# A change to a kernel

A Trainium2 kernel in raw Bass. Each change is traced through the code before it is run; then its result is given, and at the end why.

## The inputs

From the reference program:

~~~python
D_MODEL = 2048
BATCH = 1
SEQ = 256
DEPTH = 2
D_MIX = D_MODEL
RET_HEADS = 4
RET_DIM = D_MIX // 4
RET_HEAD_DIM = RET_DIM // RET_HEADS
RET_CHUNK = 128
ROPE_BASE = 10000.0
HG_HEADS = 4
HG_DIM = D_MIX // 4
HG_HEAD_DIM = HG_DIM // HG_HEADS
HG_CHUNK = 64
M_DIM = D_MIX - RET_DIM - HG_DIM
M_HEAD_DIM = 64
M_HEADS = M_DIM // M_HEAD_DIM
M_GROUPS = 2
M_STATE = 128
M_CONV = 4
M_CHUNK = 128
M_CONV_DIM = M_DIM + 2 * M_GROUPS * M_STATE
D_FF = 4 * D_MODEL
DEEPNORM_ALPHA = (2 * DEPTH) ** 0.25
DEEPNORM_BETA = (8 * DEPTH) ** -0.25
LN_EPS = 1e-5
RMS_EPS = 1e-6
N_ADA = 6
IN_SPLITS = (RET_DIM, RET_DIM, RET_DIM, RET_DIM,
             HG_DIM, HG_DIM, HG_DIM, HG_DIM,
             M_DIM, M_CONV_DIM, M_HEADS)
IN_COLS = 4 * RET_DIM + 4 * HG_DIM + M_DIM + M_CONV_DIM + M_HEADS
kernel_name = "hymba_style_ret_hgrn2_ssd_deepnorm_adaln"
_drawn_inputs = setup_inputs
def setup_inputs(seed: int = 0) -> dict:
    key = jax.random.key(seed)
    ks = jax.random.split(key, 20)
    f32 = jnp.float32
    nrm = lambda k, shp, s: jax.random.normal(k, shp, f32) * s
    dt0 = jnp.exp(jax.random.uniform(ks[12], (DEPTH, M_HEADS), f32, math.log(1e-3), math.log(1e-1)))
    return {
        "x": nrm(ks[0], (BATCH, SEQ, D_MODEL), 1.0),
        "c": nrm(ks[1], (BATCH, D_MODEL), 1.0),
        "positions": jnp.tile(jnp.arange(SEQ, dtype=jnp.int32)[None], (BATCH, 1)),
        "lb_logits": nrm(ks[2], (DEPTH, HG_DIM), 0.1),
        "w_in": nrm(ks[3], (DEPTH, D_MODEL, IN_COLS), D_MODEL ** -0.5),
        "w_out": nrm(ks[4], (DEPTH, D_MIX, D_MODEL), D_MIX ** -0.5 * DEEPNORM_BETA),
        "w_ada": nrm(ks[5], (DEPTH, D_MODEL, N_ADA * D_MODEL), 0.3 * D_MODEL ** -0.5),
        "b_ada": nrm(ks[6], (DEPTH, N_ADA * D_MODEL), 0.02),
        "ln_g": 1.0 + nrm(ks[7], (DEPTH, 2, D_MODEL), 0.02),
        "ln_b": nrm(ks[8], (DEPTH, 2, D_MODEL), 0.02),
        "hg_norm_w": 1.0 + nrm(ks[9], (DEPTH, HG_DIM), 0.02),
        "m_conv_w": nrm(ks[10], (DEPTH, M_CONV, M_CONV_DIM), M_CONV ** -0.5),
        "m_conv_b": nrm(ks[11], (DEPTH, M_CONV_DIM), 0.02),
        "m_dt_bias": dt0 + jnp.log(-jnp.expm1(-dt0)),
        "m_a_log": jnp.log(jax.random.uniform(ks[13], (DEPTH, M_HEADS), f32, 1.0, 16.0)),
        "m_d": 1.0 + nrm(ks[14], (DEPTH, M_HEADS), 0.02),
        "m_norm_w": 1.0 + nrm(ks[15], (DEPTH, M_DIM), 0.02),
        "w1": nrm(ks[16], (DEPTH, D_MODEL, D_FF), D_MODEL ** -0.5),
        "w2": nrm(ks[17], (DEPTH, D_FF, D_MODEL), D_FF ** -0.5 * DEEPNORM_BETA),
    }
def setup_inputs(seed=0):
    import zlib
    import numpy as np
    out = dict(_drawn_inputs(seed))
    spreads = {}
    factors = {'lb_logits': 5.962, 'hg_norm_w': 8.0, 'm_conv_b': 5.687, 'm_d': 8.0, 'm_norm_w': 7.327}
    for name, (base, spread) in spreads.items():
        noise = np.random.default_rng([zlib.crc32(name.encode()), seed]).standard_normal(out[name].shape)
        drawn = base * np.exp(spread * noise) if base else spread * noise
        out[name] = __import__('jax').numpy.asarray(drawn.astype(out[name].dtype))
    for name, factor in factors.items():
        out[name] = (out[name] * factor).astype(out[name].dtype)
    return out
~~~

## The kernel

This version passes the check below. Parts that the changes do not touch are left out, as marked.

~~~python
import math
from contextlib import ExitStack
import numpy as np
import concourse.bass as bass
from concourse import mybir
ALU = mybir.AluOpType
ACT = mybir.ActivationFunctionType
AX = mybir.AxisListType
F32 = mybir.dt.float32
F32R = mybir.dt.float32r
BF16 = mybir.dt.bfloat16
I32 = mybir.dt.int32
ds = bass.ds
P = 128
D = 2048
SEQ = 256
DEPTH = 2
KT = D // P
DFF = 4 * D
IN_COLS = 6672
UW = 1024
# ... lines 22 to 28 stand in the diff
POOL_END = FF0 * KT - 8
BY_POOL = [[n for n in range(7, POOL_END) if n % 4 == 3 or (n % 4 == 1 and n // KT in (2, 3, 4, 7))],
           [n for n in range(2 * KT, 5 * KT) if n % 4 == 3 or (n % 4 == 1 and n // KT in (3, 4))]]
# ... lines 32 to 47 stand in the diff
C1 = 6.28125
C2 = 0.001934814453125
C3 = TWO_PI - C1 - C2
MAGIC = 1.5 * 2.0 ** 23
K_ID, K_ML, K_TRI, K_DG = 0, 128, 128 + 9 * 128, 128 + 9 * 128 + 384
K_KEEP = K_DG + 1024
# ... lines 54 to 60 stand in the diff
    k = np.zeros((P, K_ALL), np.float32)
    k[:, K_ID:K_ID + P] = np.eye(P)
# ... lines 63 to 81 left out
def hybrid_trunk(nc, x, c, positions, lb_logits, w_in, w_out, w_ada, b_ada, ln_g, ln_b, hg_norm_w,
                 m_conv_w, m_conv_b, m_dt_bias, m_a_log, m_d, m_norm_w, w1, w2, consts, out):
    with ExitStack() as ctx:
        place = {"at": (nc.sbuf_base + 63) // 64 * 64}
        def sb(name, shape, dt=F32, at=None):
            size = int(np.prod(shape[1:])) * (2 if dt == BF16 else 4)
            if at is None:
                at = place["at"]
                place["at"] += (size + 31) // 32 * 32
            t = nc.alloc_sbuf_tensor_at(name, shape, dt, offset=at)
            return t
# ... lines 93 to 105 left out
        ACC = sb("ACC", [P, UW])
        K = sb("K", [P, K_KEEP])
# ... lines 108 to 111 left out
        ADA = sb("ADA", [P, DEPTH * 96])
# ... lines 113 to 115 left out
        MD = sb("MD", [P, DEPTH * 16])
        DTB = sb("DTB", [16, DEPTH])
# ... lines 118 to 127 stand in the diff
        cCB = sb("cCB", [P, 12])
        cCW = sb("cCW", [P, 4, 12])
# ... lines 130 to 149 left out
        def W(name, kb, shape, dt=F32):
            return sb(name, shape, dt, at=w_at + kb * KB)
# ... lines 152 to 155 left out
        V = W("V", 20, [P, 2, 512])
        SG = W("SG", 24, [P, 2, 512])
# ... lines 158 to 179 left out
        RSG = W("RSG", 12, [P, 2, 512])
# ... lines 181 to 183 left out
        RO = W("RO", 28, [P, 2, 512])
        ZS = W("ZS", 20, [P, 2, 1024])
        JUNK = W("JUNK", 16, [P, 8, P])
        TX = W("TX", 0, [P, 4, SEQ])
# ... lines 188 to 195 stand in the diff
        PACC = [[ACC, W("ACC2", 24, [P, UW])], [W("ACC3", 28, [P, UW]), W("ACC4", 4, [P, UW])]]
        RAW2 = sb("RAW2", [P, PRO_SLOTS - RAW_SLOTS, UW], at=t2h_at)
        ST = W("ST", 0, [P, 3, P])
        LMs = W("LMs", 8, [P, 1024])
        FREQ = W("FREQ", 12, [P, 64])
# ... lines 201 to 210 left out
        class Signal:
            def __init__(self, name, per=0, first=0):
                self.sem = ctx.enter_context(nc.semaphore(name))
                self.per, self.first = per, first
            def at(self, layer, count):
                return self.first + layer * self.per + count
# ... lines 217 to 221 left out
        unit_done = Signal("unit_done", NUNIT, W_SLOTS)
        set_free = Signal("set_free", 7)
        ada_in = [Signal(f"ada_in{i}", 16 * 96) for i in range(2)]
        ada_mac = Signal("ada_mac", 192, 64 + 2)
        ada_sum = Signal("ada_sum", 12, 4)
        ada_cols = Signal("ada_cols", 12, 4)
# ... lines 228 to 233 left out
        t2_T = Signal("t2_T", 3)
        t2_hi = Signal("t2_hi", 16)
        t2_ready = Signal("t2_ready", 16)
# ... lines 237 to 245 left out
        hg_e = Signal("hg_e", 8)
# ... lines 247 to 278 left out
        m_sq = Signal("m_sq", 1)
# ... lines 280 to 284 left out
        r_sm = Signal("r_sm", 4)
# ... lines 286 to 294 stand in the diff
        ln_norm = Signal("ln_norm", 6)
        ln_mul = Signal("ln_mul", 6)
        ff_relu = Signal("ff_relu", 32)
        ff_sq = Signal("ff_sq", 32)
# ... lines 299 to 329 left out
        x_r = x.rearrange("b (r p) n -> p (b r) n", p=P)
# ... lines 331 to 350 stand in the diff
            return a + 1 + 2
# ... lines 352 to 370 left out
        def bc(ap, shape):
            return ap.broadcast_to(shape)
        block = ctx.enter_context(nc.Block())
        @block.sync
        def _(sp):
            def ada_load(a):
# ... lines 377 to 383 stand in the diff
                if layer == 0 and n < RAW_SLOTS:
                    sp.wait_ge(ada_mac.sem, 2 + 64 - PRO_SLOTS + n + 1)
                else:
                    sp.wait_ge(unit_done.sem, unit_done.at(layer, n + 1) - RAW_SLOTS)
                w = src.shape[1]
                sp.dma_start(RAW[:, slot, 0:w], src).then_inc(raw_in[slot].sem, 16)
            for a in range(64):
                if a >= PRO_SLOTS:
                    sp.wait_ge(ada_mac.sem, a - PRO_SLOTS + 3)
                dst, arrived = pro_slot(a)
# ... lines 394 to 423 left out
        def _(pool):
# ... lines 425 to 429 left out
            pool.memset(SSQ[:, :], 1.0).then_inc(ada_mac.sem, 2)
# ... lines 431 to 439 left out
            def add_y(layer, k, half):
                for b in range(4):
                    r, col = b // 2, half * UW + (b % 2) * 512
                    pool.wait_ge(gated.sem, gated.at(layer, k + b + 1))
                    xc = X[:, r, col:col + 512]
                    pool.tensor_tensor(xc, xc, Y4[:, b, :], ALU.add).then_inc(x_add.sem, 1)
            def last_add(layer, k):
                for c in range(2):
                    pool.wait_ge(gated.sem, gated.at(layer, k + c + 1))
                    xc = X[:, 1, UW + c * 512:UW + (c + 1) * 512]
                    pool.tensor_tensor(xc, xc, Y4[:, 2 + c, :], ALU.add).then_inc(x_last.sem, 1)
            def load_ln(layer, s):
                pool.dma_start(LNG[:, :], ln_g_r[ds(layer * 2 + s, 1), :].squeeze(0).partition_broadcast(P)
# ... lines 453 to 458 stand in the diff
                        pool.wait_ge(x_ready.sem, x_ready.at(layer, 4 * s + 1))
                    pool.wait_ge(ln_mul.sem, ln_mul.at(layer, 3 * s + ch))
                    xc = X[:, :, ch * 512:(ch + 1) * 512]
                    pool.tensor_tensor(xc, xc, bc(LNB[:, ch * 512:(ch + 1) * 512].unsqueeze(1), [P, 2, 512]),
                                       ALU.add).then_inc(x_ready.sem, 1)
            for layer in range(DEPTH):
                link.start(layer)
                for p in range(FF0):
                    for kt in range(KT):
# ... lines 468 to 470 left out
                        if p in (2, 3) and kt in HG_X1:
# ... lines 472 to 477 left out
                            pool.tensor_tensor(E2[:, i % 2, 0:7, :], E2[:, i % 2, 0:7, :],
                                               bc(kk.unsqueeze(1), [P, 7, P]), ALU.mult).then_inc(hg_ek.sem, 1)
# ... lines 480 to 505 left out
                        if at in ((5, 4), (5, 8)):
                            r = kt // 4 - 1
                            if r == 0:
                                pool.wait_ge(set_free.sem, set_free.at(layer, 5))
# ... lines 510 to 517 left out
                            pool.tensor_tensor(qh[:, :, 0, :], ah[:, :, 0, :], bh[:, :, 1, :], ALU.subtract)
                            ins = pool.tensor_tensor(qh[:, :, 1, :], bh[:, :, 0, :], ah[:, :, 1, :], ALU.add)
                            if r == 0:
                                link(ins)
                            else:
# ... lines 523 to 535 stand in the diff
                        if by_pool(layer, n + AHEAD):
# ... lines 537 to 539 left out
                            pool.tensor_tensor(WL[:, k, 0:w], RAW[:, k, 0:w],
# ... lines 541 to 546 stand in the diff
                for ch in range(4):
# ... lines 548 to 557 left out
        def _(act):
# ... lines 559 to 611 left out
            def t2_chunk(layer, which, p, banks, kt0, count0, weights=None):
                act.wait_ge(t2_T.sem, t2_T.at(layer, which))
                for i, b in enumerate(banks):
                    kt, k = kt0 + 2 * i, count0 + 2 * i
                    if k >= 6:
                        act.wait_ge(t2_ready.sem, t2_ready.at(layer, k - 2))
# ... lines 618 to 622 left out
            def layer_norm_rows(layer, s, then=None):
                rsqrt(layer, 4 + s, 2)
                act.wait_ge(rs_out.sem, rs_out.at(layer, 4 + s))
                for ch in range(1, 4):
                    for r in range(2):
                        xc = X[:, r, ch * 512:(ch + 1) * 512]
                        ins = act.activation(xc, xc, ACT.Identity, bias=NMR[:, r:r + 1], scale=RR[:, r:r + 1])
# ... lines 630 to 640 stand in the diff
                if p == 0:
                    act.activation(QT[:, 0:2, :], bank(0, 0)[:, :], ACT.Copy)
                    act.activation(QT[:, 2:4, :], bank(0, 1)[:, :], ACT.Copy)
                    act.activation(EQ[:, 0:4, :], bank(0, 2)[:, :], ACT.Sigmoid)
                    ins = act.activation(EQ[:, 4:8, :], bank(0, 3)[:, :], ACT.Sigmoid)
                elif p in (1, 5):
                    val, gate = (V, SG) if p == 1 else (RVv, RSG)
# ... lines 648 to 658 left out
                elif p == 4:
                    act.wait_ge(t2_ready.sem, t2_ready.at(layer, 4))
# ... lines 661 to 682 left out
            for layer in range(DEPTH):
                link.start(layer)
                h_chunk(layer, 0, 0)
                for p in range(FF0):
                    for kt in range(KT):
# ... lines 688 to 766 left out
                        if at == (6, 4):
# ... lines 768 to 771 left out
                            act.activation(RKT[:, 2:4, :], work(6, 3)[:, :], ACT.Copy).then_inc(r_Te.sem, 1)
# ... lines 773 to 783 left out
                        if at == (7, 3):
# ... lines 785 to 788 left out
                            ins.then_inc(m_sq.sem, 1)
# ... lines 790 to 798 stand in the diff
                for g in range(GROUPS):
                    def relu_square(s, b):
                        k, kt = g * 8 + 4 * s + b, 8 * s + 2 * b
                        if b == 0:
                            act.wait_ge(unit_done.sem, unit_done.at(layer, KT * (FF0 + g * 4 + s + 1)))
                            act.wait_ge(x_add.sem, x_add.at(layer, 8 + g * 8))
                        if s or b >= 2:
                            act.wait_ge(ff_sq.sem, ff_sq.at(layer, k - 1))
                        act.activation(R[:, b % 2, :], bank(FF0 + s, b)[:, :], ACT.Relu).then_inc(ff_relu.sem, 1)
                        act.wait_ge(ff_relu.sem, ff_relu.at(layer, k + 1))
                        act.activation(T2h[:, kt:kt + 2, :], R[:, b % 2, :], ACT.Square).then_inc(ff_hi.sem, 1)
                    for m in range(4 * KT):
# ... lines 811 to 815 left out
                        if s == 0 and kt in (3, 7, 11):
                            if g < 1:
# ... lines 818 to 831 stand in the diff
        def _(dve):
            link = Order(dve, order["dve"])
            tt, ts, stt = dve.tensor_tensor, dve.tensor_scalar, dve.scalar_tensor_tensor
            def ada_mul(a):
# ... lines 836 to 838 left out
                if k == 0:
                    dve.wait_ge(ada_sum.sem, q)
                    ins = ts(ACC[:, :], w, CT[:, 0:1], None, ALU.mult)
                else:
                    dve.wait_ge(ada_mac.sem, ada_added(a - 1))
                    ins = stt(ACC[:, :], w, CT[:, k:k + 1], ACC[:, :], ALU.mult, ALU.add)
                ins.then_inc(ada_mac.sem, 1)
# ... lines 846 to 855 stand in the diff
                    ins = ts(ANG[:, r, :], FREQ[:, :], POSF[:, r:r + 1], None, ALU.mult)
                dve.wait_ge(pro_pt.sem, 1)
                lb0, lb1 = PT[:, T_LB:T_LB + 4], PT[:, T_LB + 4:T_LB + 8]
                link(tt(LMX[:, :], lb0, lb1, ALU.max))
                tt(LX[:, 0:4], lb0, LMX[:, :], ALU.subtract)
                tt(LX[:, 4:8], lb1, LMX[:, :], ALU.subtract).then_inc(pro_dve.sem, 1)
# ... lines 862 to 865 left out
                ts(ANG[:, :, :], ANG[:, :, :], 3.1415925, -3.1415925, ALU.min, ALU.max).then_inc(pro_dve.sem, 1)
# ... lines 867 to 933 left out
            def layer_norm_rows(layer, s, stats, units=(), then=None):
# ... lines 935 to 938 left out
                ts(RV[:, 0:2], MV[:, :, 1], LN_EPS, None, ALU.add).then_inc(rs_in.sem, 1)
# ... lines 940 to 945 left out
                stt(NMR[:, :], MV[:, :, 0], -1.0, RR[:, 0:2], ALU.mult, ALU.mult).then_inc(rs_out.sem, 1)
# ... lines 947 to 950 left out
                for ch in range(1, 4):
                    dve.wait_ge(ln_norm.sem, ln_norm.at(layer, 3 * s + ch))
                    xc = X[:, :, ch * 512:(ch + 1) * 512]
                    tt(xc, xc, bc(LNG[:, ch * 512:(ch + 1) * 512].unsqueeze(1), [P, 2, 512]), ALU.mult
                       ).then_inc(ln_mul.sem, 1)
                    if ch == 1 and then:
# ... lines 957 to 973 stand in the diff
                        col = UW + c * 512
                        tt(Y4[:, 2 * r + c, :], bank(p, 2 * r + c)[:, :], GB[:, col:col + 512], ALU.mult
                           ).then_inc(gated.sem, 1)
                for c in range(2):
                    xc = X[:, 0, UW + c * 512:UW + c * 512 + 512]
                    dve.wait_ge(gated.sem, gated.at(layer, k + c + 3))
                    tt(xc, xc, Y4[:, c, :], ALU.add).then_inc(x_add.sem, 2)
            def sub_layer_cols(layer, s):
# ... lines 982 to 992 stand in the diff
                    sh = 3 - tap
                    ins = stt(dst[:, j, sh:SEQ], src[:, j, 0:SEQ - sh], cCW[:, tap, t:t + 1], dst[:, j, sh:SEQ],
                              ALU.mult, ALU.add)
# ... lines 996 to 999 left out
            def hg_mask(layer, i, p):
# ... lines 1001 to 1008 left out
                dve.tensor_reduce(SM[:, :], MS[:, :, :].rearrange("p l i -> p i l"), AX.X, ALU.add
                                  ).then_inc(hg_sm.sem, 1)
            for n in range(W_SLOTS):
                lo_split(0, n)
# ... lines 1013 to 1019 stand in the diff
                dve.tensor_copy(cMNW[:, :], PT[:, ds(layer * 8 + T_MNW, 8)])
                dve.tensor_copy(cCW[:, :, :], PT[:, ds(layer * 48 + T_CW, 48)])
                dve.tensor_copy(cLB[:, :], LBT[:, ds(layer * 4, 4)])
                dve.tensor_copy(cOML[:, :], OML[:, ds(layer * 4, 4)])
                dve.tensor_copy(cMD[:, :], MD[:, ds(layer * 16, 16)])
# ... lines 1025 to 1027 left out
                for p in range(FF0):
                    for kt in range(KT):
# ... lines 1030 to 1032 left out
                            lo_split(layer, n + AHEAD)
                        if p == 0 and kt in (3, 7, 11):
# ... lines 1035 to 1041 stand in the diff
                                fh = EQ[:, 2 * h:2 * h + 2, :]
                                ts(fh, fh, cOML[:, h:h + 1], cLB[:, h:h + 1], ALU.mult, ALU.add
                                   ).then_inc(hg_f.sem, 1)
                            dve.wait_ge(hg_f.sem, hg_f.at(layer, 4))
                            ts(KTt[:, :, :], EQ[:, :, :], -1.0, 1.0, ALU.mult, ALU.add).then_inc(hg_k.sem, 1)
                        if p in (2, 3) and kt in HG_X1:
                            i = (p - 2) * 4 + HG_X1.index(kt)
                            h, t = divmod(i, 2)
                            dve.wait_ge(hg_e.sem, hg_e.at(layer, i + 1))
# ... lines 1051 to 1063 left out
                        if at == (4, 4):
                            dve.wait_ge(set_free.sem, set_free.at(layer, 4))
# ... lines 1066 to 1118 left out
                        if at == (7, 2):
                            dve.wait_ge(set_free.sem, set_free.at(layer, 7))
# ... lines 1121 to 1124 left out
                        if at == (7, 3):
                            dve.wait_ge(m_sq.sem, m_sq.at(layer, 1))
                            rms(layer, 3, 4, 512)
                            dve.wait_ge(rs_out.sem, rs_out.at(layer, 3))
                            for b in range(4):
                                xs = XS[:, b // 2, (b % 2) * 512:(b % 2 + 1) * 512]
                                ins = ts(xs, xs, RR[:, b:b + 1], None, ALU.mult)
# ... lines 1132 to 1147 stand in the diff
                    for m in range(4 * KT):
                        s, kt = divmod(m, KT)
                        n = FF0 * KT + g * 64 + m
                        if (g or m + AHEAD >= W_SLOTS) and n + AHEAD < NUNIT:
                            lo_split(layer, n + AHEAD)
                        if s == 0 and kt in (3, 7, 11):
                            if g < 1:
# ... lines 1155 to 1161 stand in the diff
                            b = kt - 1
                            dve.wait_ge(ff_relu.sem, ff_relu.at(layer, g * 8 + 4 * (s - 1) + b + 1))
                            if s == 2 or b >= 2:
                                dve.wait_ge(ff_ready.sem, ff_ready.at(layer, g * 8 + 4 * (s - 1) + b - 1))
                            stt(SQ[:, b % 2, :], bank(FF0 + s - 1, b)[:, :], 0.0, R[:, b % 2, :], ALU.max, ALU.mult
                                ).then_inc(ff_sq.sem, 1)
                        if s in (1, 2) and 2 <= kt <= 5:
                            b = kt - 2
                            dve.wait_ge(ff_hi.sem, ff_hi.at(layer, g * 8 + 4 * (s - 1) + b + 1))
                            dve.wait_ge(ff_sq.sem, ff_sq.at(layer, g * 8 + 4 * (s - 1) + b + 1))
                            t = 8 * (s - 1) + 2 * b
                            tt(T2l[:, t:t + 2, :], SQ[:, b % 2, :].rearrange("p (a b) -> p a b", a=2),
# ... lines 1174 to 1194 stand in the diff
                        lo_split(layer + 1, n)
                link.end("dve")
        @block.tensor
        def _(pe):
            mm, tr = pe.matmul, pe.transpose
            def ada_sums(mac_count, bank_ap):
                pe.wait_ge(ada_mac.sem, mac_count)
# ... lines 1202 to 1207 stand in the diff
            ins.then_inc(pro_T.sem, 1)
            for q in range(4):
                if q:
                    pe.wait_ge(ada_cols.sem, q)
                else:
                    pe.wait_ge(pro_in.sem, 16 * 7)
                pe.wait_ge(ada_mac.sem, 16 * (q + 1) + 2)
# ... lines 1215 to 1222 left out
                ins.then_inc(ada_sum.sem, 1)
            pe.wait_ge(ada_cols.sem, 4)
# ... lines 1225 to 1235 left out
            def unit(layer, n, m, p, kt, left, kind, first, last):
# ... lines 1237 to 1246 left out
                else:
                    tiles = 4 if kind == "bc" else 8
                    for j in range(tiles):
                        dst = bank(p, j // 2)[:, (j % 2) * SEQ:(j % 2 + 1) * SEQ]
# ... lines 1251 to 1270 left out
            def hg_scores(layer, i, p):
# ... lines 1272 to 1279 left out
                if t == 1:
                    if i in HG_EARLY:
                        pe.wait_ge(hg_e.sem, hg_e.at(layer, i + 2))
# ... lines 1283 to 1285 left out
            def hg_output(layer, i, p):
# ... lines 1287 to 1291 left out
                if t == 1:
                    pe.wait_ge(hg_sx.sem, hg_sx.at(layer, (i + 1) // 2))
                    ins = mm(o, SX[:, :], V[:, 0, cols], start=False, stop=True)
                ins.then_inc(hg_o.sem, 1)
            def rows_to_t2(src, bank_of, n):
                for j in range(n):
                    for r in range(2):
# ... lines 1299 to 1311 stand in the diff
                    if p == 1:
                        pe.wait_ge(hT_hi.sem, hT_hi.at(layer, 16))
                    if p >= 2:
                        pe.wait_ge(set_free.sem, set_free.at(layer, p - 1))
# ... lines 1316 to 1321 left out
                    if p == 5:
                        pe.wait_ge(m_sm.sem, m_sm.at(layer, 2))
# ... lines 1324 to 1339 stand in the diff
                            pe.wait_ge(hT_ready.sem, hT_ready.at(layer, kt + 1))
# ... lines 1341 to 1346 left out
                        if p in (2, 3) and kt in HG_X:
# ... lines 1348 to 1350 left out
                            if i in (0, 4):
                                pe.wait_ge(set_free.sem, set_free.at(layer, p))
# ... lines 1353 to 1355 left out
                        if at in HG_O:
                            if at == (4, 4):
                                pe.wait_ge(set_free.sem, set_free.at(layer, 4))
# ... lines 1359 to 1371 left out
                        if at == (4, 11):
                            pe.wait_ge(xs_rows.sem, xs_rows.at(layer, 2))
                            pe.wait_ge(dt_cum.sem, dt_cum.at(layer, 1))
                            for r in range(2):
                                for w, src in enumerate((DTT, CUM)):
                                    c0 = (2 * r + w) * 16
# ... lines 1378 to 1380 left out
                        if at in ((4, 12), (4, 13)):
# ... lines 1382 to 1386 left out
                            b_ = work(4, 3 if gr == 0 else 0)
# ... lines 1388 to 1417 left out
                        if at == (6, 3):
                            pe.wait_ge(set_free.sem, set_free.at(layer, 6))
                            pe.wait_ge(r_rot.sem, r_rot.at(layer, 1))
                            for w in range(2):
                                for h in range(4):
                                    for t in range(2):
                                        c0 = w * 512 + h * P
# ... lines 1425 to 1447 left out
                        if at == (7, 8):
# ... lines 1449 to 1456 stand in the diff
                        else:
# ... lines 1458 to 1482 stand in the diff
                                pe.wait_ge(ff_sq.sem, ff_sq.at(layer, g * 8 + 4 * (s - 1)))
# ... lines 1484 to 1488 left out
                        if s == 0:
# ... lines 1490 to 1517 stand in the diff
    import concourse.bacc as _bacc
# ... lines 1519 to 1522 left out
    for name in _INS + ["consts"]:
        a = constants() if name == "consts" else np.ascontiguousarray(inputs[name])
        arrays[f"in_{name}"] = a
        args.append(nc.dram_tensor(f"in_{name}", a.shape, mybir.dt.from_np(a.dtype), kind="ExternalInput").ap())
    args.append(nc.dram_tensor("out_0", (1, SEQ, D), F32, kind="ExternalOutput").ap())
# ... lines 1528 to 1530 left out
~~~

## The check

Each version is built for the chip and then run in the instruction-level simulator with its race detector on. The run must end, and the outputs must be finite and agree with the reference within bounds. A version can fail by a data race, a semaphore race, a deadlock, NaN or inf, wrong values, a read of memory that it has not written, or a refusal by the build. The simulator fills memory that was never written with NaN and refuses most reads of bytes that still belong to an earlier tile. The race detector takes semaphore waits and drains, with what follows from them, as order. Queue order serves between TensorE's matmuls and transposes, except in the row-tile case below; on another engine it does not order a compute instruction's write after an earlier compute instruction's read, whatever the distance. It also counts as data races, when nothing orders them, two engines on one PSUM bank and 32-partition quadrant, reads included; two matmuls from different row tiles of one tiling mode into one bank and quadrant; and two Pool instructions in which different Q7 cores both read or both write the same 16 partitions, the cores being counted from each operand's start partition. A wait on an engine's compute instruction covers its earlier compute instructions. Most reads of SBUF or PSUM bytes last written under another tensor's name are refused, padding included.

## Change 1, to the kernel above

~~~diff
--- before.py
+++ after.py
@@ -22,7 +22,7 @@
 RAW_SLOTS, W_SLOTS = 10, 6
 PRO_SLOTS = 16
 AHEAD = 4
-ADA_LAG = 4
+ADA_LAG = 6
 NPASS = 25
 NUNIT = NPASS * KT
 FF0 = 9
@@ -32,16 +32,18 @@
 GROUPS = 4
 ALPHA = (2 * DEPTH) ** 0.25
 LN_EPS, RMS_EPS = 1e-5, 1e-6
-ADA_PLAN = [[(4, 0, 20), (5, 24, 44), (6, 48, 68), (7, 72, 92), (8, 96, 116), (9, 120, 140),
-             (10, 144, 166), (11, 166, 185), (12, 185, 204), (13, 208, 230), (14, 230, 249), (15, 249, 268),
-             (16, 272, 300), (17, 304, 332), (18, 336, 364), (19, 368, 396)],
-            [(20, 0, 20), (21, 22, 44), (22, 84, 116), (23, 117, 140)]]
+ADA_SEQ = [0, 1, 2, 3, 6, 7, 8, 9, 4, 5, 10, 11, 12, 13, 14, 15, 18, 19, 20, 21, 16, 17, 22, 23]
+ADA_POS = {q: s for s, q in enumerate(ADA_SEQ)}
+ADA_PLAN = [[(6, 0, 18), (7, 19, 34), (8, 35, 50), (9, 75, 92), (4, 93, 114), (5, 115, 137),
+             (10, 144, 168), (11, 169, 195), (12, 196, 218), (13, 219, 248), (14, 249, 266),
+             (15, 267, 294), (18, 295, 315), (19, 316, 342), (20, 343, 364), (21, 365, 392)],
+            [(16, 84, 114), (17, 115, 137), (22, 144, 168), (23, 169, 195)]]
 ADA_AT = [{}, {}]
 ADA_DUE = [{due: q for q, _, due in plan} for plan in ADA_PLAN]
 for plan, at_ in zip(ADA_PLAN, ADA_AT):
     for q_, n0, due in plan:
         for k_ in range(16):
-            at_.setdefault(n0 + k_ * (due - n0) // 16, []).append(16 * q_ + k_)
+            at_.setdefault(n0 + k_ * (due - n0) // 16, []).append(16 * ADA_POS[q_] + k_)
 COL0 = [2048, 3072, 5120, 6144, 0, 1024, 4096]
 OUT_ORDER = [4, 5, 6, 7, 0, 1, 2, 3] + list(range(8, 16))
 TWO_PI = 2 * math.pi
@@ -54,7 +56,7 @@
 K_LM, K_FREQ = K_KEEP, K_KEEP + 1024
 K_ALL = K_FREQ + 64
 T_C, T_HGW, T_CB, T_MNW, T_CW, T_LB = 192, 208, 216, 240, 256, 352
-LINKS = {"act": 0, "dve": 65, "pool": 7}
+LINKS = {"act": 0, "dve": 59, "pool": 7}
 def constants():
     t = np.arange(P)[:, None]
     r = np.arange(P)[None, :]
@@ -118,10 +120,6 @@
         NA = sb("NA", [16, DEPTH])
         SC = sb("SC", [P, 2, KT])
         SH = sb("SH", [P, 2, KT])
-        GC = sb("GC", [P, KT])
-        GCh = sb("GCh", [P, KT], F32R)
-        GCl = sb("GCl", [P, KT], F32R)
-        IDR = sb("IDR", [P, P], F32R)
         cLB = sb("cLB", [P, 4])
         cOML = sb("cOML", [P, 4])
         cHGW = sb("cHGW", [P, 4])
@@ -188,8 +186,8 @@
         TM = {1: W("TM1", 20, [P, 4, SEQ]), 2: W("TM2", 8, [P, 4, SEQ])}
         TM[3] = TM[2]
         HJ = W("HJ", 0, [P, P])
-        GB = W("GB", 8, [P, D])
-        LNG = W("LNG", 16, [P, D])
+        LNG = W("LNG", 8, [P, D])
+        GB = W("GB", 16, [P, D])
         LNB = W("LNB", 24, [P, D])
         Y4 = W("Y4", 0, [P, 4, 512])
         R, SQ = Y4[:, 0:2, :], Y4[:, 2:4, :]
@@ -286,9 +284,7 @@
         r_o = Signal("r_o", 1)
         r_oe = Signal("r_oe", 1)
         r_rows = Signal("r_rows", 1)
-        g_cols = Signal("g_cols", 3)
-        g_bc = Signal("g_bc", 3)
-        g_ready = Signal("g_ready", 3)
+        gb_in = [Signal(f"gb_in{i}", 32) for i in range(2)]
         gated = Signal("gated", 40)
         x_add = Signal("x_add", 40)
         ln_gb_in = Signal("ln_gb_in", 64)
@@ -331,20 +327,25 @@
         out_r = out.rearrange("b (r p) n -> p (b r) n", p=P)
         ident = K[:, K_ID:K_ID + P]
         ones = K[:, K_TRI + P:K_TRI + P + 1]
+        ones_all = K[:, K_TRI + P:K_TRI + 2 * P]
         HG_X, HG_X1, HG_S, HG_M = [2, 5, 8, 11], [3, 6, 9, 12], [6, 9, 12, 15], [7, 10, 13, 15]
         HG_O = [(2, 8), (2, 11), (2, 14), (3, 4), (3, 8), (3, 11), (3, 14), (4, 4)]
         CONV = [(3, 4), (3, 5), (3, 7), (3, 8), (3, 10), (3, 11), (3, 13), (3, 14)]
         HG_EARLY = (1, 5)
         M_CUM, M_ARG = [3, 4, 5, 6, 7, 8, 10, 11], [4, 5, 6, 7, 8, 9, 11, 12]
         M_MUL, M_Y = [5, 6, 7, 8, 9, 10, 12, 13], [6, 7, 8, 9, 11, 12, 13, 14]
-        def ada_bank(p):
-            return 1 if p < 4 else 3
+        def ada_bank(n):
+            return 1 if n < 2 * KT else 3
         def width(p):
             return 528 if p == 3 else UW
         def bank(p, b):
             return PB[4 * (p % 2) + b]
         def work(p, b):
             return PB[4 * (1 - p % 2) + b]
+        def is_gate(q):
+            return q % 12 // 2 in (2, 5)
+        def cols_at(layer, q):
+            return ADA_POS[12 * layer + q] + 1
         def ada_arrived(a):
             return ada_in[a % 2].sem, 16 * ((a - 64) // 2 + 1)
         def ada_added(a):
@@ -377,7 +378,7 @@
                 q, k = divmod(a, 16)
                 if a >= 64 + 2:
                     sp.wait_ge(ada_mac.sem, ada_added(a - 2))
-                row, col = q // 12 * D + k * P, q % 12 * UW
+                row, col = ADA_SEQ[q] // 12 * D + k * P, ADA_SEQ[q] % 12 * UW
                 sp.dma_start(ADR[:, a % 2, :], w_ada_r[row:row + P, col:col + UW]).then_inc(ada_in[a % 2].sem, 16)
             def raw_load(layer, n, src):
                 slot = raw_slot(layer, n)
@@ -453,6 +454,10 @@
                                ).then_inc(ln_gb_in.sem, 16)
                 pool.dma_start(LNB[:, :], ln_b_r[ds(layer * 2 + s, 1), :].squeeze(0).partition_broadcast(P)
                                ).then_inc(ln_gb_in.sem, 16)
+            def load_gate_bias(layer, s, half):
+                pool.dma_start(GB[:, half * UW:(half + 1) * UW],
+                               b_ada[ds(layer, 1), (2 + 3 * s) * D + half * UW:(2 + 3 * s) * D + (half + 1) * UW
+                                     ].squeeze(0).partition_broadcast(P)).then_inc(gb_in[half].sem, 16)
             def ln_add(layer, s):
                 for ch in range(1, 4):
                     if ch == 1:
@@ -523,13 +528,17 @@
                                 ins.then_inc(r_rot.sem, 1)
                         if at == (6, 10):
                             pool.wait_ge(r_oe.sem, r_oe.at(layer, 1))
+                            load_gate_bias(layer, 0, 0)
                             link(pool.tensor_tensor(RO[:, :, :], RO[:, :, :], RSG[:, :, :], ALU.mult))
                             pool.wait_ge(rs_out.sem, rs_out.at(layer, 2))
                             ro8 = RO[:, :, :].rearrange("p t (h d) -> p (t h) d", d=P)
                             pool.tensor_tensor(ro8, ro8, bc(RR[:, 0:8].unsqueeze(2), [P, 8, P]), ALU.mult
                                                ).then_inc(r_rows.sem, 1)
-                        if at == (7, 10):
-                            pool.wait_ge(t2_T.sem, t2_T.at(layer, 3))
+                        if at == (7, 5):
+                            pool.wait_ge(m_sq.sem, m_sq.at(layer, 1))
+                            load_gate_bias(layer, 0, 1)
+                        if at == (7, 12):
+                            pool.wait_ge(t2_ready.sem, t2_ready.at(layer, 16))
                             load_ln(layer, 0)
                         if at == (8, 2):
                             add_y(layer, 0, 0)
@@ -541,6 +550,9 @@
                                                WH[:, wh_slot(layer, m), 0:w].bitcast(F32), ALU.subtract
                                                ).then_inc(lo_pool.sem, 1)
                 last_add(layer, 4)
+                pool.wait_ge(gated.sem, gated.at(layer, 8))
+                for half in range(2):
+                    load_gate_bias(layer, 1, half)
                 ln_add(layer, 0)
                 pool.wait_ge(x_ready.sem, x_ready.at(layer, 4))
                 load_ln(layer, 1)
@@ -630,11 +642,6 @@
                     ins.then_inc(ln_norm.sem, 1)
                     if ch == 1 and then:
                         then()
-            def gate_rows(layer, k, p, parts):
-                act.wait_ge(g_bc.sem, g_bc.at(layer, k))
-                for i, b in enumerate(parts):
-                    ins = act.activation(GB[:, b * 512:(b + 1) * 512], work(p, i)[:, :], ACT.Copy)
-                ins.then_inc(g_ready.sem, 1)
             def evacuate(layer, p):
                 act.wait_ge(unit_done.sem, unit_done.at(layer, KT * (p + 1)))
                 halves = [(r, h) for r in range(2) for h in range(2)]
@@ -790,9 +797,6 @@
                             rsqrt(layer, 3, 4)
                         if at == (7, 9):
                             t2_chunk(layer, 3, 7, (0, 1, 2, 3), 8, 8, cMNW)
-                        if at == (7, 13):
-                            act.wait_ge(t2_ready.sem, t2_ready.at(layer, 16))
-                            gate_rows(layer, 1, 7, range(4))
                 for n in range(FF0 * KT + AHEAD, FF0 * KT + W_SLOTS):
                     hi_split(layer, n)
                 layer_norm_rows(layer, 0, lambda: h_chunk(layer, 1, 0))
@@ -818,14 +822,9 @@
                                 h_chunk(layer, 1, (kt + 1) // 4)
                         if s in (1, 2) and 1 <= kt <= 4:
                             relu_square(s - 1, kt - 1)
-                        if m == 39:
-                            if g < 1:
-                                gate_rows(layer, 2, FF0 + s, (0, 1))
                     if g == GROUPS - 1 and layer < DEPTH - 1:
                         for n in range(W_SLOTS):
                             hi_split(layer + 1, n)
-                    if g < 1:
-                        gate_rows(layer, 3, FF0 + 3, (2, 3))
                 layer_norm_rows(layer, 1)
                 link.end("act")
         @block.vector
@@ -846,10 +845,22 @@
             def ada_out(sum_count, col, bank_ap):
                 dve.wait_ge(ada_sum.sem, sum_count)
                 tt(ADA[:, ds(col, 8)], bank_ap[:, 0:8], PT[:, ds(col, 8)], ALU.add).then_inc(ada_cols.sem, 1)
+            def gate_out(q, p):
+                layer, s, half = q // 12, q % 12 // 6, q % 2
+                dve.wait_ge(ada_sum.sem, ADA_POS[q] + 1)
+                dve.wait_ge(gb_in[half].sem, gb_in[half].at(layer, 16 * (s + 1)))
+                for h in range(2):
+                    gb = GB[:, half * UW + h * 512:half * UW + (h + 1) * 512]
+                    ins = stt(gb, work(p, 2 + h)[:, :], 1.0, gb, ALU.add, ALU.add)
+                ins.then_inc(ada_cols.sem, 1)
+            def conditioning_out(q, p, b):
+                if is_gate(q):
+                    gate_out(q, p)
+                else:
+                    ada_out(ADA_POS[q] + 1, q * 8, work(p, b))
             def tables():
                 dve.wait_ge(pro_in.sem, 16 * 7)
                 dve.wait_ge(pro_st.sem, 16 * 9)
-                dve.tensor_copy(IDR[:, :], K[:, 0:P])
                 dve.tensor_copy(LM[:, :], LMs[:, :])
                 link(dve.tensor_copy(POSF[:, :], POSI[:, :]))
                 for r in range(2):
@@ -957,17 +968,17 @@
                         then()
                         for n in units:
                             lo_split(layer, n)
-            def gate_y(layer, p, k, half, passes, ready):
+            def gate_y(layer, p, k, half, passes, gate):
                 dve.wait_ge(unit_done.sem, passes)
-                dve.wait_ge(g_ready.sem, g_ready.at(layer, ready))
+                dve.wait_ge(ada_cols.sem, cols_at(layer, gate))
                 if k:
                     dve.wait_ge(x_add.sem, x_add.at(layer, k))
                 for b in range(4):
                     col = half * UW + (b % 2) * 512
                     tt(Y4[:, b, :], bank(p, b)[:, :], GB[:, col:col + 512], ALU.mult).then_inc(gated.sem, 1)
-            def last_gate_y(layer, p, k, passes, ready):
+            def last_gate_y(layer, p, k, passes, gate):
                 dve.wait_ge(unit_done.sem, passes)
-                dve.wait_ge(g_ready.sem, g_ready.at(layer, ready))
+                dve.wait_ge(ada_cols.sem, cols_at(layer, gate))
                 dve.wait_ge(x_add.sem, x_add.at(layer, k))
                 for r in (1, 0):
                     for c in range(2):
@@ -982,11 +993,6 @@
                 a0 = layer * 96 + 48 * s
                 ts(SC[:, s, :], ADA[:, ds(a0 + 16, 16)], 1.0, None, ALU.add)
                 dve.tensor_copy(SH[:, s, :], ADA[:, ds(a0, 16)]).then_inc(cols_set.sem, 1)
-            def gate_cols(layer, k, a0, c0, n):
-                g, hi = GC[:, c0:c0 + n], GCh[:, c0:c0 + n]
-                link(ts(g, ADA[:, ds(layer * 96 + a0 + c0, n)], 1.0, None, ALU.add))
-                link(dve.tensor_copy(hi, g))
-                tt(GCl[:, c0:c0 + n], g, hi.bitcast(F32), ALU.subtract).then_inc(g_cols.sem, 1)
             def conv(layer, src, dst, j, t, last):
                 dve.wait_ge(cv_in.sem, cv_in.at(layer, t + 1))
                 for tap in (2, 1, 0):
@@ -1013,7 +1019,7 @@
             ada_out(4, 24, PB[4])
             for layer in range(DEPTH):
                 link.start(layer)
-                dve.wait_ge(ada_cols.sem, ada_cols.at(layer, 0))
+                dve.wait_ge(ada_cols.sem, cols_at(layer, 3))
                 sub_layer_cols(layer, 0)
                 dve.tensor_copy(cHGW[:, :], PT[:, ds(layer * 4 + T_HGW, 4)])
                 dve.tensor_copy(cCB[:, :], PT[:, ds(layer * 12 + T_CB, 12)])
@@ -1035,7 +1041,7 @@
                             h_chunk(layer, 0, (kt + 1) // 4)
                         if n - 2 in ADA_DUE[layer]:
                             q = ADA_DUE[layer][n - 2]
-                            ada_out(q + 1, q * 8, work(p, ada_bank(p)))
+                            conditioning_out(q, p, ada_bank(n - 2))
                         if at == (1, 3):
                             dve.wait_ge(set_free.sem, set_free.at(layer, 1))
                             for h in range(4):
@@ -1132,16 +1138,13 @@
                             ins.then_inc(m_rows.sem, 1)
                         if at == (7, 9):
                             t2_chunk(layer, 3, 8, 8, 8)
-                        if at == (7, 11):
-                            dve.wait_ge(ada_cols.sem, ada_cols.at(layer, 2))
-                            gate_cols(layer, 1, 32, 0, 16)
                         if at == (8, 1):
-                            gate_y(layer, 7, 0, 0, unit_done.at(layer, KT * (8)), 1)
+                            gate_y(layer, 7, 0, 0, unit_done.at(layer, KT * (8)), 4)
                         if at == (8, 8):
                             row_stats(layer, (0, 1), x_add.at(layer, 4))
-                dve.wait_ge(ada_cols.sem, ada_cols.at(layer, 6))
+                dve.wait_ge(ada_cols.sem, cols_at(layer, 9))
                 sub_layer_cols(layer, 1)
-                last_gate_y(layer, 8, 4, unit_done.at(layer, KT * FF0), 1)
+                last_gate_y(layer, 8, 4, unit_done.at(layer, KT * FF0), 5)
                 layer_norm_rows(layer, 0, row_stats(layer, (2, 3), x_add.at(layer, 8), 2),
                                 [FF0 * KT + AHEAD, FF0 * KT + AHEAD + 1], lambda: h_chunk(layer, 1, 0))
                 for g in range(GROUPS):
@@ -1155,7 +1158,7 @@
                                 h_chunk(layer, 1, (kt + 1) // 4)
                         if n - 2 in ADA_DUE[layer]:
                             q = ADA_DUE[layer][n - 2]
-                            ada_out(q + 1, q * 8, work(FF0 + s, 3))
+                            conditioning_out(q, FF0 + s, 3)
                         for a in ADA_AT[layer].get(n, ()):
                             ada_mul(a)
                         if s in (1, 2) and 1 <= kt <= 4:
@@ -1174,21 +1177,16 @@
                                T2h[:, t:t + 2, :].bitcast(F32), ALU.subtract).then_inc(ff_ready.sem, 1)
                         if m == 1:
                             if g > 0:
-                                gate_y(layer, FF0 + 3, g * 8 + 4, 1, unit_done.at(layer, KT * (g * 4 + FF0)), 3)
-                        if m in (34, 63):
-                            if g < 1:
-                                i = 0 if m == 34 else 1
-                                dve.wait_ge(ada_cols.sem, ada_cols.at(layer, 7 + i))
-                                gate_cols(layer, 2 + i, 80, 8 * i, 8)
+                                gate_y(layer, FF0 + 3, g * 8 + 4, 1, unit_done.at(layer, KT * (g * 4 + FF0)), 11)
                         if m == 49:
-                            gate_y(layer, FF0 + 2, g * 8 + 8, 0, unit_done.at(layer, KT * (g * 4 + FF0 + 3)), 2)
+                            gate_y(layer, FF0 + 2, g * 8 + 8, 0, unit_done.at(layer, KT * (g * 4 + FF0 + 3)), 10)
                         if m == 58:
                             if g > GROUPS - 2:
                                 row_stats(layer, (0, 1), x_add.at(layer, 36))
                     if g == GROUPS - 1 and layer < DEPTH - 1:
                         for n in range(AHEAD):
                             lo_split(layer + 1, n)
-                last_gate_y(layer, FF0 + 3, 36, unit_done.at(layer, KT * NPASS), 3)
+                last_gate_y(layer, FF0 + 3, 36, unit_done.at(layer, KT * NPASS), 11)
                 layer_norm_rows(layer, 1, row_stats(layer, (2, 3), x_add.at(layer, 40), 4))
                 if layer < DEPTH - 1:
                     for n in range(AHEAD, W_SLOTS):
@@ -1202,6 +1200,16 @@
                 for i in range(8):
                     ins = mm(bank_ap[:, i:i + 1], ACC[:, i * P:(i + 1) * P], ones, start=True, stop=True)
                 ins.then_inc(ada_sum.sem, 1)
+            def gate_sums(mac_count, p):
+                pe.wait_ge(ada_mac.sem, mac_count)
+                for h in range(2):
+                    ins = mm(work(p, 2 + h)[:, :], ones_all, ACC[:, h * 512:(h + 1) * 512], start=True, stop=True)
+                ins.then_inc(ada_sum.sem, 1)
+            def conditioning_sums(q, p, b):
+                if is_gate(q):
+                    gate_sums(16 * (ADA_POS[q] + 1) + 2, p)
+                else:
+                    ada_sums(16 * (ADA_POS[q] + 1) + 2, work(p, b))
             pe.wait_ge(pro_st.sem, 16 * 9)
             for j, rows in enumerate((P, P, 104)):
                 ins = tr(PB[0][:, j * P:j * P + rows], ST[0:rows, j, :], ident[0:rows, 0:rows])
@@ -1299,13 +1307,6 @@
                         ins = tr(bank_of(j // 2)[:, (j % 2) * SEQ + r * P:(j % 2) * SEQ + (r + 1) * P],
                                  src[:, r, j * P:(j + 1) * P], ident)
                 ins.then_inc(t2_T.sem, 1)
-            def gate_broadcast(layer, k, p, kts):
-                pe.wait_ge(g_cols.sem, g_cols.at(layer, k))
-                for i, kt in enumerate(kts):
-                    dst = work(p, i // 4)[:, (i % 4) * P:(i % 4 + 1) * P]
-                    mm(dst, bc(GCh[:, kt:kt + 1], [P, P]), IDR[:, :], start=True, stop=False)
-                    ins = mm(dst, bc(GCl[:, kt:kt + 1], [P, P]), IDR[:, :], start=False, stop=True)
-                ins.then_inc(g_bc.sem, 1)
             for layer in range(DEPTH):
                 for p in range(FF0):
                     kind = "bc" if p == 3 else "cols" if p in (0, 2) else "rows"
@@ -1324,16 +1325,15 @@
                         pe.wait_ge(dt_ready.sem, dt_ready.at(layer, 1))
                     if p == 6:
                         pe.wait_ge(m_ye.sem, m_ye.at(layer, 2))
-                        pe.wait_ge(ada_cols.sem, ada_cols.at(layer, 4))
                     if p == 7:
                         pe.wait_ge(t2_hi.sem, t2_hi.at(layer, 8))
                     if p == 8:
-                        pe.wait_ge(g_ready.sem, g_ready.at(layer, 1))
+                        pe.wait_ge(t2_hi.sem, t2_hi.at(layer, 16))
                     for kt in range(KT):
                         n = p * KT + kt
                         at = (p, kt)
                         if n - 3 in ADA_DUE[layer]:
-                            pe.wait_ge(ada_cols.sem, ADA_DUE[layer][n - 3] + 1)
+                            pe.wait_ge(ada_cols.sem, ADA_POS[ADA_DUE[layer][n - 3]] + 1)
                         if p == 0 and kt in (0, 2, 6, 10):
                             x_transpose(layer, 0, (kt + 2) // 4)
                         if p == 0:
@@ -1449,8 +1449,6 @@
                             pe.wait_ge(set_free.sem, set_free.at(layer, 7))
                             pe.wait_ge(m_rows.sem, m_rows.at(layer, 1))
                             rows_to_t2(XS, lambda b: work(7, b), 8)
-                        if at == (7, 12):
-                            gate_broadcast(layer, 1, 7, range(16))
                         if p >= 7:
                             pe.wait_ge(t2_ready.sem, t2_ready.at(layer, kt + 1 if p == 7 else 16))
                             left, lk = (T2h, T2l), OUT_ORDER[kt]
@@ -1458,25 +1456,25 @@
                             left, lk = (HTh, HTl), kt
                         unit(layer, n, n, p, lk, left, kind, kt == 0, kt == KT - 1)
                         if n in ADA_DUE[layer]:
-                            b_ = ada_bank(p)
+                            b_ = ada_bank(n)
                             if p == 1:
                                 pe.wait_ge(set_free.sem, set_free.at(layer, 1))
-                            if p == 2:
-                                pe.wait_ge(hg_e.sem, hg_e.at(layer, 4))
+                            if p in (2, 3):
+                                pe.wait_ge(set_free.sem, set_free.at(layer, p))
                             if p == 5:
                                 pe.wait_ge(m_arg.sem, m_arg.at(layer, 8))
                             if p == 7:
                                 pe.wait_ge(set_free.sem, set_free.at(layer, 7))
                             if p == 8:
                                 pe.wait_ge(gated.sem, gated.at(layer, 4))
-                            ada_sums(16 * (ADA_DUE[layer][n] + 1) + 2, work(p, b_))
+                            conditioning_sums(ADA_DUE[layer][n], p, b_)
                 for g in range(GROUPS):
                     for m in range(4 * KT):
                         s, kt = divmod(m, KT)
                         p = FF0 + s
                         if kt == 0:
                             if s == 0:
-                                pe.wait_ge(ada_cols.sem, ada_cols.at(layer, 6))
+                                pe.wait_ge(ada_cols.sem, cols_at(layer, 5))
                             if s < 2:
                                 pe.wait_ge(gated.sem, gated.at(layer, g * 8 + 4 + 4 * s))
                             else:
@@ -1490,28 +1488,22 @@
                             pe.wait_ge(hT_ready.sem, hT_ready.at(layer, 16 + kt + 1))
                         if s == 2 and kt % 2 == 0:
                             pe.wait_ge(ff_ready.sem, ff_ready.at(layer, g * 8 + kt // 2 + 1))
-                        if m == 38:
-                            if g < 1:
-                                pe.wait_ge(ff_sq.sem, ff_sq.at(layer, 8))
-                                gate_broadcast(layer, 2, p, range(8))
                         left = (HTh, HTl) if s < 2 else (T2h, T2l)
                         unit(layer, g * 64 + FF0 * KT + m, m, p, kt, left, "cols" if s < 2 else "rows",
                              kt == 0, kt == KT - 1)
                         n = FF0 * KT + g * 64 + m
                         if n in ADA_DUE[layer]:
-                            if s == 1:
+                            if s == 0:
+                                pe.wait_ge(gated.sem, gated.at(layer, g * 8 + 8))
+                            elif s == 1:
                                 pe.wait_ge(ff_sq.sem, ff_sq.at(layer, g * 8 + 4))
                             elif s == 2:
                                 pe.wait_ge(ff_sq.sem, ff_sq.at(layer, g * 8 + 8))
                             else:
                                 pe.wait_ge(gated.sem, gated.at(layer, g * 8 + 12))
-                            ada_sums(16 * (ADA_DUE[layer][n] + 1) + 2, work(p, 3))
+                            conditioning_sums(ADA_DUE[layer][n], p, 3)
                         if n - 3 in ADA_DUE[layer]:
-                            pe.wait_ge(ada_cols.sem, ADA_DUE[layer][n - 3] + 1)
-                        if m == 63:
-                            if g < 1:
-                                gate_broadcast(layer, 3, p, range(8, 16))
-                                pe.wait_ge(g_ready.sem, g_ready.at(layer, 3))
+                            pe.wait_ge(ada_cols.sem, ADA_POS[ADA_DUE[layer][n - 3]] + 1)
 _INS = ["x", "c", "positions", "lb_logits", "w_in", "w_out", "w_ada", "b_ada", "ln_g", "ln_b", "hg_norm_w",
         "m_conv_w", "m_conv_b", "m_dt_bias", "m_a_log", "m_d", "m_norm_w", "w1", "w2"]
 def kernel(**inputs):
~~~

### Trace

1. Hunks, in order.
 - `ADA_LAG` 4 to 6.
 - `ADA_SEQ`, `ADA_POS`, a new `ADA_PLAN`; `ADA_AT` now holds position-based indices.
 - `LINKS["dve"]` 65 to 59.
 - `GC`, `GCh`, `GCl`, `IDR` removed. LNG moves to 8..16 KiB and GB to 16..24.
 - `g_*` signals become `gb_in[0..1]`.
 - `ones_all`, `ada_bank(n)`, `is_gate`, `cols_at` added.
 - SP takes its row and column through `ADA_SEQ`.
 - Pool gains `load_gate_bias` at (6,10), (7,5) and after `last_add`; `load_ln` moves to (7,12).
 - ACT loses `gate_rows`.
 - DVE gains `gate_out` and `conditioning_out`, loses `gate_cols`; `gate_y` waits on `ada_cols`.
 - PE gains `gate_sums`, loses `gate_broadcast`; waits around the sums change.

2. Order of the sums. Positions 4..19 of `ADA_SEQ` are 6,7,8,9,4,5,10..15,18..21, which is plan 0's order; 20..23 are 16,17,22,23, which is plan 1. The accumulation index therefore rises by one throughout. The first unit of position 5 (q=7) sits at n=19 and `dve.wait_ge(ada_sum.sem, q)` asks for 5, which PE gives after unit 18. Every later n0 is above the previous due: 93 over 92, 115 over 114, 144 over 137, 169 over 168, up to 365 over 364. The prologue's q 0..3 are unchanged, so `ada_out(4, 24, PB[4])` stands.

3. Are thresholds right? `cols_at(0,3)`=4, `cols_at(0,9)`=8, `cols_at(0,4)`=9, `cols_at(0,5)`=10, `cols_at(0,11)`=12; `cols_at(1,3)`=16, `cols_at(1,9)`=20, `cols_at(1,5)`=22. The count reaches 16 at layer 0's n=296, before layer 1 starts. q=10 is finished on DVE at n=170 (m=26), before `gate_y` at m=49; q=11 at m=53, before g=1, m=1. Closed.

4. Links. `gate_cols` had two `link(` calls and ran three times a layer, so six go: 65-6=59. The new DVE and Pool code adds none.

5. Gate arithmetic. `is_gate` picks q%12 in 4,5,10,11, which is columns 4096.. and 10240... `(2 + 3*s)*D` is 4096 for s=0 and 10240 for s=1, and half is q%2. GB becomes sum + 1 + bias, the old gate. `ones_all` needs 128 columns of ones at K_TRI+P; the old code shows only the first. The lines that fill it are left out. A 384-wide block beginning with a triangle fits a block of ones, but that stays unproved. The matmul is fp32 with N=512, one 2 KiB bank, legal by the Trainium skill's PSUM page. The `stt` has one PSUM and one SBUF tensor input, also legal there.

6. `gb_in` counts. Layer 0, s=0 waits 16, s=1 waits 32; layer 1 waits 48 and 64. The s=1 load follows `gated.at(layer, 8)`, after all eight GB products and hence after DVE's earlier `gb_in` waits. Each half has its own semaphore, so no two DMAs share one in flight.

7. Space in W: GB half 0 is 16..20, half 1 is 20..24. JUNK is 16..20. Could a square still write JUNK after `r_oe`? Pool overwrites RO straight after that wait, so squares that read RO must precede `r_oe`; ACT's square lines are left out, including whether the m_sq ones use JUNK. Half 1 overlaps ZS (20..28), and `m_sq` is a wait on the step after ZS's gating. LNG 8..16 overlaps TM3 (8..12) and RSG (12..16); `pool.wait_ge(t2_ready.sem, t2_ready.at(layer, 16))` follows the last t2 chunk, and RSG's last printed read is behind `r_rows`, earlier in that chain. At the next layer LNG's last read is `ln_mul`, before `x_ready`, the transposes and pass 0's evacuation.

8. Banks, attention passes. q=6, n=18: work(1,1)=PB[1] behind `set_free` 1, read at n=20, PE waits at n=21. q=7, n=34 at (2,2): work(2,3)=PB[7], released at the start of (2,5), before that kt's HG_X and before scores at (2,6). q=8, n=50 at (3,2): PB[3], released only at (3,5), while `hg_output` runs at (3,4). Does that output use bank 3? Its bank line is left out. In the old code q=6 was due at 68, (4,4), into work(4,3), right after `hg_output` in the same kt, with no printed wait for the evacuation between; an output in bank 3 would have its evacuation read collide with that sum. The passing old run speaks against bank 3. Whether the first HG_X at (2,2) reaches bank 3 is not printed. q=9, n=92 keeps the old place, bank and wait.

9. Gates in passes 7 and 8. q=4, n=114 at (7,2): work(7,2..3)=PB[2],PB[3] after `set_free` 7; DVE reads at (7,4); PE waits at (7,5), ahead of `rows_to_t2` at (7,8). DVE waits for `gb_in[0]`, loaded at (6,10). q=5, n=137 at (8,9): PB[6],PB[7] after `gated` 4, which ends `gate_y` on pass 7's banks; released at (8,12). Pass 8's own PB[0..3] are covered by `t2_ready` 16, already awaited at the last unit of pass 7.

10. FF passes. q=10, m=24, s=1: PB[6],PB[7], `ff_sq` 4 covers all four reads, and ReLU reads come before those. q=11, m=51, s=3: PB[6],PB[7], `gated` 12 comes from `gate_y` at m=49. New s=0 cases are q=12 (g=1, m=10) and q=19 (g=3, m=6): PB[3], whose last reader is `gate_y` at m=1 giving `gated` g*8+8, the very count awaited. All are released three units later, before those banks' next pass. The removed m=63 wait on `g_ready` thus has a substitute at m=54.

11. Deadlock? Each PE wait at a due is on DVE or ACT work at an earlier or equal n: `gated` 12 at m=49 for due 51, `ff_sq` at kt 4 for due m=22. DVE then waits on PE at due+1, and PE needs DVE only to due+2 at n=due+3. The s=0 `gb_in` loads hang on ACT signals of earlier units. The SP loop using `ADA_LAG` is left out. If the load follows raw n+6, that raw waits only for unit n-4, which does not need DVE beyond n. The Pool wait on `gated` 8 needs only DVE's products in `last_gate_y`, not Pool.

12. Forecast. No printed line shows a fault. The riskiest new access is q=8's sum at (3,2) beside `hg_output` at (3,4); the old due-68 placement and the wait at (3,5) close it indirectly. Second is JUNK's use under GB half 0, where `r_oe` is the closing line. Hidden bank, junk and constant lines leave some risk of a race or wrong values, yet a pass is the likelier result.

Verdict before the run: it passes the check (chance of passing: 77 in 100).

### Result

The version passed the check. It also gave the right result on a Trainium2 chip.

## Why change 1 passed

A near version failed with a data race:

~~~text
PsumBankConflict: PSUM bank conflict (core 0): Activation READ(PB7) and the earlier PE WRITE(PB7) both use PSUM bank 7, partitions 0-31, and nothing orders them: the earlier instruction is PE instruction #1923 and engine Activation is only synchronized with PE instructions through #1907.
Prior Instruction I-12747 :  PE Matmult out=[dt.float32@PB7_set+3:[[512, 128], [1, 1]]] in=[dt.float32@K_59_set+1408:[[2688, 128], [1, 1]], dt.float32@ACC_58_set+384:[[1024, 128], [1, 128]]] start_tensor_calc=True stop_tensor_calc=True tile_size=(128, 128) tile_position=(0, 0) 
[cut]
~~~

From that version to this one:

~~~diff
--- before.py
+++ after.py
@@ -35,7 +35,7 @@
 ADA_SEQ = [0, 1, 2, 3, 6, 7, 8, 9, 4, 5, 10, 11, 12, 13, 14, 15, 18, 19, 20, 21, 16, 17, 22, 23]
 ADA_POS = {q: s for s, q in enumerate(ADA_SEQ)}
-ADA_PLAN = [[(6, 0, 18), (7, 19, 34), (8, 35, 50), (9, 80, 96), (4, 97, 114), (5, 115, 137),
-             (10, 144, 168), (11, 169, 195), (12, 196, 218), (13, 219, 248), (14, 249, 270),
-             (15, 271, 294), (18, 295, 318), (19, 319, 342), (20, 343, 366), (21, 367, 392)],
+ADA_PLAN = [[(6, 0, 18), (7, 19, 34), (8, 35, 50), (9, 75, 92), (4, 93, 114), (5, 115, 137),
+             (10, 144, 168), (11, 169, 195), (12, 196, 218), (13, 219, 248), (14, 249, 266),
+             (15, 267, 294), (18, 295, 315), (19, 316, 342), (20, 343, 364), (21, 365, 392)],
             [(16, 84, 114), (17, 115, 137), (22, 144, 168), (23, 169, 195)]]
 ADA_AT = [{}, {}]
~~~

The fragile place was the bank of q=9's sum at the pass 5/6 boundary. Here its due is 92, (5,12): `work(5,3)` is PB3, and `pe.wait_ge(m_arg.sem, m_arg.at(layer, 8))` stands before the sum.

The near version put it at 96, (6,0). `work(6,3)` is PB7, one of pass 5's own output banks. The due branch has no wait for p == 6, and `set_free` 6 is first waited at (6,3).

ACT's `evacuate` starts after pass 5's last unit and reads that bank. The message fits: a PE write `PB7_set+3` from `ACC_58_set+384`, the fourth matmul of `ada_sums`, #1923, with ACT synchronized through #1907. Sixteen instructions fit one `rows` unit of twelve plus four sums; that count is an inference, since the unit's loop is left out. The ACT read is not named, so pass 5's evacuation is the likely one.

The other moved dues, 270, 318 and 366, are not tied to the message. By the printed code they too had to move: each sits at kt 14, so `conditioning_out` two units later takes `work` of the next pass, which is another bank than the sum's (for 270, PB3 where the PE wrote PB7). That fault was not run by itself.

The deciding rule, in the message and on the PSUM page: two engines on one bank and quadrant need order. The chip run gave the right result.

The trace in hindsight. The forecast was right. What decided it is one clause of step 8: q=9 at 92 "keeps the old place, bank and wait". That is true of the due at 92, which was q=7's in the old plan; q=9 itself was due at 140 there. It does not show that (6,0) would have been open.

Step 11, "needs only DVE's products in `last_gate_y`, not Pool": that function also waits `x_add` 4, which Pool's `add_y(layer, 0, 0)` supplies earlier in Pool's program; no cycle follows.

Step 12, "the wait at (3,5) close it indirectly": that wait comes after `hg_output` at (3,4), so it cannot order that output.

Steps 5, 7, 8 and 11 rested partly on left-out lines: the ones block, JUNK and ZS use, the `hg_output` bank, the `ADA_LAG` load. The simulator pass settles these as checker faults for this version.

To carry over. When a side result borrows PSUM banks of the other parity, and its due moves, recompute pass, bank and the wait for that pass; a due at a pass's first units can land in banks whose evacuation is still running.
